# A change to a kernel

A Trainium2 kernel in Tile for eight cores. Each change is traced through the code before it is run; then its result is given, and at the end why.

## The reference

~~~python
import jax, jax.numpy as jnp
from jax import lax
import numpy as np
D_MODEL = 1024
BATCH = 1
SEQ = 256
DEPTH = 1
CHUNK = 64
MIX_W = D_MODEL
POOL_W = MIX_W // 2
CONV_W = MIX_W - POOL_W
POOL_WINDOWS = (2, 4, 8, 16)
N_POOL_GROUPS = len(POOL_WINDOWS)
POOL_GROUP_W = POOL_W // N_POOL_GROUPS
N_CONV_GROUPS = 4
CONV_K = 3
IN_PROJ_W = POOL_W + 3 * CONV_W
MEM_LEN = 256
N_XHEADS = 4
XHEAD_DIM = D_MODEL // N_XHEADS
N_EXPERTS = 32
TOP_K = 4
D_FF = D_MODEL
SWIGLU_LIMIT = 7.0
SWIGLU_ALPHA = 1.702
EXPERT_BLOCK = 256
RMS_EPS = 1e-5
kernel_name = "hybrid_pool_conv_xattn_moe_encoder"
def rmsnorm(x, g):
    xf = x.astype(jnp.float32)
    y = xf * lax.rsqrt(jnp.mean(xf * xf, axis=-1, keepdims=True) + RMS_EPS)
    return (y * g.astype(jnp.float32)).astype(x.dtype)
def pool_mixer(u, w_pool, pool_scale):
    b, s, _ = u.shape
    ug = u.reshape(b, s, N_POOL_GROUPS, POOL_GROUP_W)
    cs = jnp.cumsum(ug.astype(jnp.float32), axis=1)
    pos = jnp.arange(1, s + 1, dtype=jnp.float32)
    outs = []
    for g, w in enumerate(POOL_WINDOWS):
        c = cs[:, :, g]
        prev = jnp.pad(c, ((0, 0), (w, 0), (0, 0)))[:, :s]
        cnt = jnp.minimum(pos, float(w))[None, :, None]
        outs.append((c - prev) / cnt - ug[:, :, g].astype(jnp.float32))
    d = jnp.stack(outs, axis=2).astype(u.dtype)
    y = jnp.einsum('bsgc,gcd->bsgd', d, w_pool).reshape(b, s, POOL_W)
    return y * pool_scale
def gated_short_conv(gb, gc, v, conv_w):
    z = gc * v
    rhs = conv_w[:, None, :]
    zc = lax.conv_general_dilated(z, rhs, window_strides=(1,), padding=[(CONV_K - 1, 0)],
                                  dimension_numbers=('NWC', 'WIO', 'NWC'),
                                  feature_group_count=CONV_W)
    return gb * zc
def mem_cross_attention(hn, mn, w_q, w_k, w_v, w_o):
    b, s, _ = hn.shape
    m = mn.shape[1]
    q = (hn @ w_q).reshape(b, s, N_XHEADS, XHEAD_DIM)
    k = (mn @ w_k).reshape(b, m, N_XHEADS, XHEAD_DIM)
    v = (mn @ w_v).reshape(b, m, N_XHEADS, XHEAD_DIM)
    sc = jnp.einsum('bshd,bmhd->bhsm', q, k).astype(jnp.float32) * (XHEAD_DIM ** -0.5)
    p = jax.nn.softmax(sc, axis=-1).astype(v.dtype)
    o = jnp.einsum('bhsm,bmhd->bshd', p, v).reshape(b, s, D_MODEL)
    return o @ w_o
def routed_experts(hn, w_router, b_router, w_gate_up, b_gate_up, w_down, b_down):
    b, s, d = hn.shape
    t = b * s
    xt = hn.reshape(t, d)
    logits = xt.astype(jnp.float32) @ w_router.astype(jnp.float32) + b_router.astype(jnp.float32)
    top_val, top_idx = lax.top_k(logits, TOP_K)
    gates = jax.nn.softmax(top_val, axis=-1)
    a = t * TOP_K
    flat_e = top_idx.reshape(a).astype(jnp.int32)
    flat_tok = jnp.repeat(jnp.arange(t, dtype=jnp.int32), TOP_K)
    flat_gate = gates.reshape(a)
    order = jnp.argsort(flat_e)
    sorted_e = flat_e[order]
    counts = jnp.bincount(flat_e, length=N_EXPERTS).astype(jnp.int32)
    starts = jnp.cumsum(counts) - counts
    padded = ((counts + EXPERT_BLOCK - 1) // EXPERT_BLOCK) * EXPERT_BLOCK
    pstarts = jnp.cumsum(padded) - padded
    rank = jnp.arange(a, dtype=jnp.int32) - starts[sorted_e]
    dest = pstarts[sorted_e] + rank
    p_len = a + N_EXPERTS * EXPERT_BLOCK
    n_blocks = p_len // EXPERT_BLOCK
    tok_buf = jnp.zeros((p_len,), jnp.int32).at[dest].set(flat_tok[order])
    gate_buf = jnp.zeros((p_len,), jnp.float32).at[dest].set(flat_gate[order])
    block_start = jnp.arange(n_blocks, dtype=jnp.int32) * EXPERT_BLOCK
    block_e = jnp.clip(jnp.searchsorted(pstarts, block_start, side='right') - 1, 0, N_EXPERTS - 1).astype(jnp.int32)
    def block_step(acc, blk):
        tok, g, e = blk
        xb = xt[tok]
        gu = xb @ w_gate_up[e] + b_gate_up[e]
        x_glu = jnp.minimum(gu[:, :D_FF], SWIGLU_LIMIT)
        x_lin = jnp.clip(gu[:, D_FF:], -SWIGLU_LIMIT, SWIGLU_LIMIT)
        act = (x_lin + 1) * (x_glu * jax.nn.sigmoid(SWIGLU_ALPHA * x_glu))
        y = act @ w_down[e] + b_down[e]
        acc = acc.at[tok].add((y.astype(jnp.float32) * g[:, None]).astype(acc.dtype))
        return acc, None
    acc, _ = lax.scan(block_step, jnp.zeros_like(xt),
                      (tok_buf.reshape(n_blocks, EXPERT_BLOCK),
                       gate_buf.reshape(n_blocks, EXPERT_BLOCK), block_e))
    return acc.reshape(b, s, d)
def setup_float32(seed: int = 0) -> dict:
    key = jax.random.key(0)
    ks = jax.random.split(key, 24)
    f32 = jnp.float32
    nrm = lambda k, shape, scale: jax.random.normal(k, shape, f32) * scale
    gain = lambda k, shape: 1.0 + 0.05 * jax.random.normal(k, shape, f32)
    L = DEPTH
    return {
        "x": jax.random.normal(ks[0], (BATCH, SEQ, D_MODEL), f32),
        "mem": jax.random.normal(ks[1], (BATCH, MEM_LEN, D_MODEL), f32),
        "g_mix": gain(ks[2], (L, D_MODEL)),
        "w_in": nrm(ks[3], (L, D_MODEL, IN_PROJ_W), D_MODEL ** -0.5),
        "w_pool": nrm(ks[4], (L, N_POOL_GROUPS, POOL_GROUP_W, POOL_GROUP_W), POOL_GROUP_W ** -0.5),
        "pool_scale": 1.0 + 0.1 * jax.random.normal(ks[5], (L, POOL_W), f32),
        "conv_w": nrm(ks[6], (L, CONV_K, CONV_W), CONV_K ** -0.5),
        "w_out": nrm(ks[7], (L, MIX_W, D_MODEL), MIX_W ** -0.5),
        "g_xattn": gain(ks[8], (L, D_MODEL)),
        "g_mem": gain(ks[9], (L, D_MODEL)),
        "w_q": nrm(ks[10], (L, D_MODEL, D_MODEL), D_MODEL ** -0.5),
        "w_k": nrm(ks[11], (L, D_MODEL, D_MODEL), D_MODEL ** -0.5),
        "w_v": nrm(ks[12], (L, D_MODEL, D_MODEL), D_MODEL ** -0.5),
        "w_o": nrm(ks[13], (L, D_MODEL, D_MODEL), D_MODEL ** -0.5),
        "g_moe": gain(ks[14], (L, D_MODEL)),
        "w_router": nrm(ks[15], (L, D_MODEL, N_EXPERTS), D_MODEL ** -0.5),
        "b_router": nrm(ks[16], (L, N_EXPERTS), 0.01),
        "w_gate_up": nrm(ks[17], (L, N_EXPERTS, D_MODEL, 2 * D_FF), D_MODEL ** -0.5),
        "b_gate_up": nrm(ks[18], (L, N_EXPERTS, 2 * D_FF), 0.01),
        "w_down": nrm(ks[19], (L, N_EXPERTS, D_FF, D_MODEL), D_FF ** -0.5),
        "b_down": nrm(ks[20], (L, N_EXPERTS, D_MODEL), 0.01),
        "g_final": gain(ks[21], (D_MODEL,)),
    }
def reference_float32(x, mem, g_mix, w_in, w_pool, pool_scale, conv_w, w_out,
              g_xattn, g_mem, w_q, w_k, w_v, w_o,
              g_moe, w_router, b_router, w_gate_up, b_gate_up, w_down, b_down,
              g_final):
    h = x
    for l in range(DEPTH):
        hn = rmsnorm(h, g_mix[l])
        proj = hn @ w_in[l]
        u = proj[..., :POOL_W]
        gb = proj[..., POOL_W:POOL_W + CONV_W]
        gc = proj[..., POOL_W + CONV_W:POOL_W + 2 * CONV_W]
        v = proj[..., POOL_W + 2 * CONV_W:]
        y_pool = pool_mixer(u, w_pool[l], pool_scale[l])
        y_conv = gated_short_conv(gb, gc, v, conv_w[l])
        h = h + jnp.concatenate([y_pool, y_conv], axis=-1) @ w_out[l]
        h = h + mem_cross_attention(rmsnorm(h, g_xattn[l]), rmsnorm(mem, g_mem[l]),
                                    w_q[l], w_k[l], w_v[l], w_o[l])
        h = h + routed_experts(rmsnorm(h, g_moe[l]), w_router[l], b_router[l],
                               w_gate_up[l], b_gate_up[l], w_down[l], b_down[l])
    return rmsnorm(h, g_final)
_drawn_inputs = setup_float32
def setup_float32(seed=0):
    import zlib
    import numpy as np
    out = dict(_drawn_inputs(seed))
    spreads = {}
    factors = {'g_xattn': 3.219,
     'g_mem': 4.112,
     'b_gate_up': 35.745,
     'b_down': 40.721,
     'g_moe': 2.812,
     'b_router': 7.214}
    for name, (base, spread) in spreads.items():
        noise = np.random.default_rng([zlib.crc32(name.encode()), seed]).standard_normal(out[name].shape)
        drawn = base * np.exp(spread * noise) if base else spread * noise
        out[name] = __import__('jax').numpy.asarray(drawn.astype(out[name].dtype))
    for name, factor in factors.items():
        out[name] = (out[name] * factor).astype(out[name].dtype)
    return out
def setup_inputs():
    return {k: jnp.asarray(v).astype(jnp.bfloat16) for k, v in setup_float32(0).items()}
def reference(**inputs):
    out = reference_float32(**{k: v.astype(jnp.float32) for k, v in inputs.items()})
    return jax.tree.map(lambda v: v.astype(jnp.bfloat16), out)
~~~

## The kernel

This version passes the check below. Parts that the changes do not touch are left out, as marked.

~~~python
import concourse.bass as bass
import concourse.tile as tile
from concourse import mybir
BF = mybir.dt.bfloat16
F16 = mybir.dt.float16
F32 = mybir.dt.float32
I32 = mybir.dt.int32
ALU = mybir.AluOpType
ACTF = mybir.ActivationFunctionType
AX = mybir.AxisListType
ET = mybir.EngineType
EPS = 1e-5
CAP = 64
OV = CAP
DEPTH = 4
RING = 28
PIECES = ((0, 512), (512, 768), (768, 1024))
OUTS = tuple((c, c + 256) for c in range(0, 1024, 256))
A8 = ("core_a", "core_b", "hbm")
A4 = ("core_a", "core_b")
def input_shard_spec():
    return {
# ... lines 23 to 33 left out
def kernel(tc, ins, outs):
    nc = tc.nc
    out = outs[0]
    PE, DVE, ACT, POOL, SP = nc.tensor, nc.vector, nc.scalar, nc.gpsimd, nc.sync
    pid_sp = SP.partition_id()
    pid_v = DVE.partition_id()
    groups = [list(range(8))]
    def bc(ap, dim, n):
        a = ap.unsqueeze(dim)
        shape = list(a.shape)
        shape[dim] = n
        return a.broadcast_to(shape)
    with (
        tc.sbuf_pool(name="keep", bufs=1) as kp,
        tc.sbuf_pool(name="wk", bufs=1) as wk,
        tc.sbuf_pool(name="ring", bufs=RING) as ring,
        tc.psum_pool(name="ps", bufs=1) as ps,
        tc.manual_schedule(engines={ET.PE, ET.DVE, ET.Activation, ET.Pool}),
    ):
        def big(shape=(128, 512), dt=F32, name="big"):
            return ps.tile(list(shape), dt, name=name, tag="big", bufs=2)
        def res(shape=(128, 512), dt=F32, name="res"):
            return ps.tile(list(shape), dt, name=name, tag="res", bufs=2)
        def misc(shape=(128, 512), dt=F32, name="misc"):
            return ps.tile(list(shape), dt, name=name, tag="misc", bufs=2)
        def gu(shape=(128, 512), dt=F32, name="gu"):
            return ps.tile(list(shape), dt, name=name, tag="gu", bufs=2)
        def slot():
            return ring.tile([128, 2048], BF, name="w")
        rowi = kp.tile([128, 256], F32, name="rowi")
        coli = kp.tile([128, 1], F32, name="coli")
        pi = kp.tile([128, 1], I32, name="pi")
        veca = kp.tile([32, 128], BF, name="veca")
        vecb = kp.tile([64, 128], BF, name="vecb")
        wtab = kp.tile([128, 8], F32, name="wtab")
        negh = kp.tile([128, 2], F32, name="negh")
# ... lines 70 to 72 left out
        for tt in range(2):
            ACT.dma_start(out=x[:, tt, :], in_=ins["x"][0, tt * 128:(tt + 1) * 128, :])
        ACT.dma_start(out=vecb[32:33, :], in_=ins["pool_scale"][0:1, :])
        ACT.dma_start(out=vecb[33:36, 0:64], in_=ins["conv_w"][0])
        POOL.iota(rowi[:], [[1, 256]], base=0, channel_multiplier=0, allow_small_or_imprecise_dtypes=True)
        POOL.iota(coli[:], [[1, 1]], base=0, channel_multiplier=1, allow_small_or_imprecise_dtypes=True)
        POOL.iota(pi[:], [[1, 1]], base=0, channel_multiplier=1)
        for i in range(4):
            POOL.memset(wtab[:, 2 * i:2 * i + 2], float(2 ** (i + 1)))
        wi = slot()[:].rearrange("p (k n) -> p k n", k=8)
        w_in_v = ins["w_in"][0].rearrange("(k p) (s n) -> p k s n", p=128, s=4)
        for k2 in range(4):
            ks = slice(k2 * 2, k2 * 2 + 2)
            for kk in range(2):
                SP.dma_start(out=wi[:, k2 * 2 + kk, :].rearrange("p (s n) -> p s n", s=4),
                             in_=w_in_v[:, k2 * 2 + kk, :, bass.ds(pid_sp * 64, 64)])
        wpl = kp.tile([128, 128], BF, name="wpl")
        POOL.dma_start(out=veca[0:8, :], in_=ins["g_mix"][0].rearrange("(r c) -> r c", c=128))
        POOL.dma_start(out=wpl[0:64, :], in_=ins["w_pool"][0, 0])
        mem = slot()[:].rearrange("p (a d) -> p a d", a=2)
        for tt in range(2):
            POOL.dma_start(out=mem[:, tt, :], in_=ins["mem"][0, tt * 128:(tt + 1) * 128, :])
        POOL.dma_start(out=vecb[16:24, :], in_=ins["g_mem"][0].rearrange("(r c) -> r c", c=128))
        POOL.dma_start(out=vecb[24:32, :], in_=ins["g_moe"][0].rearrange("(r c) -> r c", c=128))
# ... lines 97 to 103 left out
        SP.dma_start(out=wvv, in_=ins["w_v"][0].rearrange("(k p) n -> p k n", p=128))
        wqq = slot()[:].rearrange("p (k n) -> p k n", k=8)
        SP.dma_start(out=wqq, in_=ins["w_q"][0].rearrange("(k p) n -> p k n", p=128))
        woo = slot()[:].rearrange("p (k n) -> p k n", k=2)
        SP.dma_start(out=woo, in_=ins["w_o"][0].rearrange("(k p) n -> p k n", p=128))
        gxa = kp.tile([128, 1024], BF, name="gxa")
        grow = kp.tile([33, 1024], BF, name="grow")
        POOL.dma_start(out=grow[0:1, :], in_=ins["g_xattn"][0:1, :])
        wr = kp.tile([128, 8, 32], BF, name="wr")
        gmr = kp.tile([128, 8], BF, name="gmr")
        POOL.dma_start(out=wr[:], in_=ins["w_router"][0].rearrange("(p k) n -> p k n", k=8))
        POOL.dma_start(out=gmr[:], in_=ins["g_moe"][0].rearrange("(p k) -> p k", k=8))
        brt = kp.tile([32, 32], BF, name="brt")
        POOL.dma_start(out=brt[:], in_=bc(ins["b_router"][0, :], 0, 32))
        bgu = kp.tile([128, 2048], BF, name="bgu")
        res_r = kp.tile([96, 1024], BF, name="res_r")
        res_l = kp.tile([96, 32], BF, name="res_l")
        gfin = kp.tile([32, 1024], BF, name="gfin")
        POOL.dma_start(out=res_r[64:96, :], in_=ins["b_down"][0])
        POOL.dma_start(out=grow[32:33, :], in_=ins["g_final"][:].unsqueeze(0))
        T1 = kp.tile([128, 8, 2, 256], BF, name="T1")
        T2 = kp.tile([128, 8, 2, 256], BF, name="T2")
        pb_ = kp.tile([128, 4096], BF, name="partb")
        rb_ = kp.tile([128, 4096], BF, name="recvb")
        ab_ = kp.tile([128, 2112], BF, name="gathb")
        part1 = pb_[:].rearrange("p (a d) -> p a d", a=2)
        recv1 = rb_[:].rearrange("p (a d) -> p a d", a=2)
        hn2a = ab_[:, 0:2048]
        part3 = pb_[:, 0:1024].bitcast(F16)
        recv3 = rb_[:, 0:1024].bitcast(F16)
        part5 = [pb_[:, 2 * a:2 * b].rearrange("p (a d) -> p a d", a=2) for a, b in PIECES]
        recv5 = [rb_[:, 2 * a:2 * b].rearrange("p (a d) -> p a d", a=2) for a, b in PIECES]
        hn3a = ab_[:, 0:2112].rearrange("p (a d) -> p a d", a=2)
        fin = [rb_[:, 2048 + 2 * a:2048 + 2 * b].rearrange("p (a d) -> p a d", a=2) for a, b in OUTS]
        recv6 = rb_[:, 0:2048].rearrange("p (a d) -> p a d", a=2)
        fin2 = [ab_[:, 2 * a:2 * b].rearrange("p (a d) -> p a d", a=2) for a, b in OUTS]
        hn2r = kp.tile([128, 2048], BF, name="hn2r")
        outs_ = hn2r[0:32, 0:1024]
        hn3s = hn2r[0:32, 0:1056]
        ident = kp.tile([128, 128], BF, name="ident")
        identf = kp.tile([128, 128], F32, name="identf")
        identh = kp.tile([128, 128], F16, name="identh")
        band = kp.tile([128, 2, 256], BF, name="band")
        inv = kp.tile([128, 256], F32, name="inv")
        pidf = kp.tile([128, 1], F32, name="pidf")
        winf = kp.tile([128, 1], F32, name="winf")
        gTa = kp.tile([128, 32], F32, name="gTa")
        gT = kp.tile([128, 64], F32, name="gT")
        sel = kp.tile([128, 2, 128], BF, name="sel")
        selx = kp.tile([128, 2, 128], BF, name="selx")
        sel3 = kp.tile([128, 128], BF, name="sel3")
        tri = kp.tile([128, 128], BF, name="tri")
        ones = kp.tile([128, 128], BF, name="ones")
        onef = kp.tile([128, 128], F32, name="onef")
        esel = kp.tile([128, 4, CAP], BF, name="esel")
        wrf = kp.tile([128, 8, 32], F32, name="wrf")
        brf = kp.tile([32, 32], F32, name="brf")
        zero = kp.tile([128, 32], BF, name="zero")
        DVE.memset(zero[:], 0.0)
        DVE.memset(ones[:], 1.0)
        DVE.memset(negh[:], -0.5)
        DVE.tensor_scalar(ident[:], rowi[:, 0:128], coli[:, 0:1], None, ALU.is_equal)
        DVE.tensor_copy(identf[:], ident[:])
        p16 = wk.tile([128, 2], I32, name="p16")
        pm16 = wk.tile([128, 2], F32, name="pm16")
        pxo = wk.tile([128, 1], F32, name="pxo")
        def sel_columns(m, c):
            for t in range(2):
                o = m[:, t, :].rearrange("p (g a t) -> p g a t", a=2, t=16)[:, :, t, :]
                DVE.tensor_scalar(o, bc(rowi[:, 0:16], 1, 4), c, None, ALU.is_equal)
        DVE.tensor_single_scalar(p16[:, 0:1], pi[:], 15, ALU.bitwise_and)
        DVE.tensor_single_scalar(p16[:, 1:2], pi[:], 31, ALU.bitwise_and)
        DVE.tensor_copy(pm16[:], p16[:])
        POOL.memset(sel[:], 0.0)
        POOL.memset(selx[:], 0.0)
        DVE.tensor_scalar(sel3[:].rearrange("p (g t) -> p g t", t=32), bc(rowi[:, 0:32], 1, 4), pm16[:, 1:2], None, ALU.is_equal)
        DVE.tensor_copy(identh[:], ident[:])
        DVE.tensor_copy(pidf[:], rowi[:, bass.ds(pid_v, 1)])
        DVE.tensor_copy(winf[:], wtab[:, bass.ds(pid_v, 1)])
        cnt = wk.tile([128, 256], F32, name="cnt", tag="kb", bufs=10)
        DVE.tensor_scalar(cnt[:, 0:128], rowi[:, 0:128], 1.0, winf[:, 0:1], ALU.add, ALU.min)
        dd = wk.tile([128, 256], F32, name="dd", tag="kb", bufs=10)
        m2 = wk.tile([128, 256], F32, name="m2", tag="kb", bufs=10)
        DVE.tensor_scalar(dd[:, 0:144], rowi[:, 0:144], coli[:, 0:1], None, ALU.subtract)
        DVE.tensor_scalar(m2[:, 0:144], dd[:, 0:144], 0.0, None, ALU.is_ge)
        DVE.scalar_tensor_tensor(m2[:, 0:144], dd[:, 0:144], winf[:, 0:1], m2[:, 0:144], ALU.is_lt, ALU.mult)
        m1 = wk.tile([128, 128], F32, name="m1", tag="kb", bufs=10)
        DVE.memset(band[:, 0, 144:256], 0.0)
        DVE.tensor_copy(band[:, 0, 128:144], m2[:, 128:144])
        def row_square(src, ss, tt):
            jk = wk.tile([128, 1024], BF, name="jk")
            ACT.activation(jk[:], src[:, tt, :], ACTF.Square, accum_out=ss[:, tt:tt + 1])
        def rows_finish(ss, name):
            ms = wk.tile([128, 2], F32, name=name + "_ms")
            POOL.tensor_scalar(ms[:], ss[:], 1.0 / 1024, EPS, ALU.mult, ALU.add)
            r = wk.tile([128, 2], F32, name=name + "_r")
            POOL.tensor_tensor(r[:], ms[:], negh[:], ALU.pow)
            return r
        def raw_transpose(src):
            pts = [(big, misc)[h % 2]((128, 2, 256), BF, name="pt") for h in range(4)]
            for kt in range(8):
                for tt in range(2):
                    PE.transpose(pts[kt % 4][:, kt // 4, tt * 128:(tt + 1) * 128], src[:, tt, kt * 128:(kt + 1) * 128], ident[:])
            return pts
        def gained(pts, gain, dst):
            for kt in range(8):
                p = pts[kt % 4][:, kt // 4, :]
                g = gain[:, kt:kt + 1]
                ACT.activation(dst[:, kt, 0, :], p, ACTF.Copy, scale=g)
                DVE.scalar_tensor_tensor(dst[:, kt, 1, :], p, g, dst[:, kt, 0, :], ALU.mult, ALU.subtract)
        def warm(n, f=misc, into=None):
            src = T1[:, 7:8, :, :].rearrange("p a h t -> p (a h t)")
            if into is None:
                pw = f(name="pwarm")
                for _ in range(n):
                    PE.matmul(pw[:], ident[:], src, start=True, stop=True)
            else:
                for _ in range(n):
                    PE.matmul(into, zero[:], src, start=False, stop=False, skip_group_check=True)
        DVE.scalar_tensor_tensor(m1[:], dd[:, 0:128], 0.0, cnt[:, 0:128], ALU.is_equal, ALU.mult)
        DVE.tensor_tensor(band[:, 0, 0:128], m2[:, 0:128], m1[:], ALU.subtract)
        def warm_early(n):
            pw = gu(name="pwarm")
            for _ in range(n):
                PE.matmul(pw[:, 0:128], ident[:], ident[:], start=True, stop=True)
# ... lines 229 to 234 left out
        xss = wk.tile([128, 2], F32, name="x_ss")
# ... lines 236 to 244 left out
        for kt in range(8):
# ... lines 246 to 253 left out
        uu = wk.tile([128, 2, 2, 64], BF, name="u")
        zg = wk.tile([128, 2, 128], F32, name="zg", tag="kb", bufs=10)
        gcs = wk.tile([128, 2, 64], F32, name="gcs")
        for tt in range(2):
            r = rx[:, tt:tt + 1]
            ACT.activation(uu[:, tt, 0, :], pin[tt][:, 0:64], ACTF.Copy, scale=r)
            DVE.scalar_tensor_tensor(uu[:, tt, 1, :], pin[tt][:, 0:64], r, uu[:, tt, 0, :], ALU.mult, ALU.subtract)
        DVE.tensor_copy(gT[:], pvb[:])
        for tt in range(2):
# ... lines 263 to 265 left out
            DVE.scalar_tensor_tensor(zg[:, tt, 0:64], pin[tt][:, 192:256], r, gcs[:, tt, :], ALU.mult, ALU.mult)
        warm(4, big)
        pd = misc((64, 256), name="pd")
        for hl in range(2):
            PE.matmul(pd[:], uu[:, 0, hl, :], band[:, 0, :], start=hl == 0, stop=False)
        for hl in range(2):
            PE.matmul(pd[:, 128:256], uu[:, 1, hl, :], band[:, 1, 128:256], start=False, stop=hl == 1)
        pz = big((128, 256), name="pz")
        for tt in range(2):
            PE.transpose(pz[:, tt * 128:(tt + 1) * 128], zg[:, tt, :], identf[:])
        d2 = wk.tile([128, 256], BF, name="d2")
        ACT.copy(d2[0:64, :], pd[:])
        DVE.tensor_tensor(d2[64:128, :], pd[:], d2[0:64, :], ALU.subtract)
        pp = misc((128, 256), name="pp")
        PE.matmul(pp[:], wpl[:], d2[:], start=True, stop=True)
        warm(4, gu)
        zc = wk.tile([64, 256], F32, name="zc", tag="kb", bufs=10)
        ACT.activation(zc[:], pz[0:64, :], ACTF.Copy, scale=gT[0:64, 35:36])
        gbT = wk.tile([64, 256], F32, name="gbT", tag="kb", bufs=10)
        ACT.copy(gbT[:], pz[64:128, :])
        ypf = wk.tile([128, 256], F32, name="ypf", tag="kb", bufs=10)
        yp = wk.tile([128, 2, 256], BF, name="yp", tag="kb", bufs=10)
        DVE.scalar_tensor_tensor(ypf[:], pp[:], gT[:, 32:33], inv[:], ALU.mult, ALU.mult)
        ACT.copy(yp[:, 0, :], ypf[:])
        DVE.scalar_tensor_tensor(zc[:, 1:256], pz[0:64, 0:255], gT[0:64, 34:35], zc[:, 1:256], ALU.mult, ALU.add)
        DVE.scalar_tensor_tensor(zc[:, 2:256], pz[0:64, 0:254], gT[0:64, 33:34], zc[:, 2:256], ALU.mult, ALU.add)
        DVE.tensor_tensor(yp[:, 1, :], ypf[:], yp[:, 0, :], ALU.subtract)
        DVE.tensor_tensor(zc[:], zc[:], gbT[:], ALU.mult)
        yc = wk.tile([128, 256], BF, name="yc")
        ACT.copy(yc[0:64, :], zc[:])
        DVE.tensor_tensor(yc[64:128, :], zc[:], yc[0:64, :], ALU.subtract)
        DVE.tensor_scalar(gT[:, 24:32], gT[:, 24:32], 32.0, None, ALU.mult)
        DVE.scalar_tensor_tensor(pxo[:], pidf[:], -16.0, coli[:], ALU.mult, ALU.add)
        sel_columns(selx, pxo[:, 0:1])
        sel_columns(sel, pm16[:, 0:1])
        pbs = []
        for tt in range(2):
            ts_ = slice(tt * 128, (tt + 1) * 128)
            for h in range(2):
                pb = (big, gu)[tt](name="pb")
                hs = slice(h * 512, (h + 1) * 512)
                PE.matmul(pb[:], yp[:, 0, ts_], wop[:, hs], start=True, stop=False)
                PE.matmul(pb[:], yp[:, 1, ts_], wop[:, hs], start=False, stop=False)
                pbs.append((pb, ts_, hs))
        for pb, ts_, hs in pbs:
            PE.matmul(pb[:], yc[:, ts_], woc[:, hs], start=False, stop=True)
        for i, (pb, ts_, hs) in enumerate(pbs):
            tt, h = i // 2, i % 2
            hi = part1[:, tt, h * 512:(h + 1) * 512]
            lo = part1[:, tt, 1024 + h * 512:1024 + (h + 1) * 512]
            ACT.copy(hi, pb[:])
            DVE.tensor_tensor(lo, pb[:], hi, ALU.subtract)
        for h in range(2):
            pgx = misc(name="pgx")
            PE.matmul(pgx[:], ones[0:1, :], grow[0:1, h * 512:(h + 1) * 512], start=True, stop=True)
            ACT.activation(gxa[:, h * 512:(h + 1) * 512], pgx[:], ACTF.Copy, scale=32.0)
        hist = []
        def load_chunk(e, i):
            t = slot()
            for a in (range(2) if (e, i) != (3, 11) else range(3)):
                o = t[:, (a % 2) * 1024:(a % 2 + 1) * 1024]
                if i < 8:
                    src = ins["w_gate_up"][0, e, i * 128:(i + 1) * 128, a * 1024:(a + 1) * 1024]
                elif e < 3:
                    src = ins["w_down"][0, e, (i - 8) * 256 + a * 128:(i - 8) * 256 + (a + 1) * 128, :]
                elif i < 10:
                    r = (i - 8) * 512 + a * 256
                    src = ins["w_down"][0, e, r:r + 256, 0:512].rearrange("(k p) d -> p k d", p=128)
                    o = o.rearrange("p (k d) -> p k d", k=2)
                else:
                    c = 512 + (i - 10) * 256
                    k0, k1 = ((0, 4), (4, 8))[a] if i == 10 else ((0, 4), (4, 6), (6, 8))[a]
                    src = ins["w_down"][0, e, k0 * 128:k1 * 128, c:c + 256].rearrange("(k p) d -> p k d", p=128)
                    o = t[:, k0 * 256:k1 * 256].rearrange("p (k d) -> p k d", k=k1 - k0)
                d = SP.dma_start(out=o, in_=src)
                if len(hist) >= DEPTH:
                    tc.add_manual_dep(d.ins, hist[-DEPTH].ins.name,
                                      mybir.DependencyInfo(mybir.DependencyClass.Sync, mybir.DependencyReason.DATA),
                                      reason="load depth")
                hist.append(d)
            return t
        A2A = "R (S t) a d -> S (R t) a d"
        AG = "R (a t) d -> S (R t) a d"
        with tc.collective(replica_groups=groups, sems=13, shared_outs=[rb_[:], ab_[:]]) as cc:
            s1, s2, s3, s4, s5, s6, s7, s8, s9, s10, s11, s12, s13 = cc.sems
            def a2a(dst, src, sem, pat=A2A, buf=None):
                n = cc.remote_dma_broadcast_einops(dst, src, remote_sem=sem, rearrange=pat, sizes={"t": 16})
                cc.wait_inc(sem, n, acquire=[(rb_ if buf is None else buf)[:]])
            def ag(dst, src, sem):
                n = cc.remote_dma_broadcast_einops(dst, src, remote_sem=sem, repeat=AG, sizes={"t": 16})
                cc.wait_inc(sem, n, acquire=[dst])
            a2a(recv1, part1, s1)
            POOL.memset(onef[:], 1.0)
            pr = [res(name="pr") for _ in range(2)]
            for h in range(2):
                for tt in range(2):
                    PE.matmul(pr[h][:], selx[:, tt, :], x[:, tt, h * 512:(h + 1) * 512], start=tt == 0, stop=False,
                              skip_group_check=True)
            mpt = raw_transpose(mem)
            mss = wk.tile([128, 2], F32, name="m_ss")
            gained(mpt, gT[:, 16:24], T2[:])
            kT = kp.tile([128, 2, 2, 256], BF, name="kT")
            vv = kp.tile([128, 2, 256], F16, name="vv")
            pks = [gu((128, 256), name="pk") for _ in range(2)]
            pvs = [big((128, 256), name="pvv") for _ in range(2)]
            for i in range(4):
                kt, hl = i // 2, i % 2
                for dt_ in range(2):
                    PE.matmul(pks[dt_][:], wkk[:, kt, dt_ * 128:(dt_ + 1) * 128], T2[:, kt, hl, :], start=i == 0, stop=False)
            row_square(mem, mss, 0)
            row_square(mem, mss, 1)
            rm = rows_finish(mss, "m")
            def rows_square(pr, n, name):
                ss = [wk.tile([128, 1], F32, name=name + "_ss%d" % h) for h in range(2)]
                for h in range(2):
                    jk = wk.tile([128, 512], BF, name="jkq", tag="kb", bufs=10)
                    ACT.activation(jk[0:n, :], pr[h][0:n, :], ACTF.Square, accum_out=ss[h][0:n, :])
                ms = wk.tile([128, 1], F32, name=name + "_ms")
                DVE.tensor_scalar(ms[0:n, :], ss[0][0:n, :], ss[1][0:n, 0:1], 1024 * EPS, ALU.add, ALU.add)
                r = wk.tile([128, 1], F32, name=name + "_r")
                POOL.tensor_tensor(r[0:n, :], ms[0:n, :], negh[0:n, 0:1], ALU.pow)
                return r
            warm(5)
            for h in range(2):
                for i in range(4):
                    tt, hl = i // 2, i % 2
                    c = hl * 1024 + h * 512
                    PE.matmul(pr[h][:], sel[:, tt, :], recv1[:, tt, c:c + 512], start=False, stop=i == 3,
                              skip_group_check=True)
            dgs = []
            for tt in range(2):
                dg = wk.tile([128, 128], F32, name="dg", bufs=2)
                DVE.tensor_scalar(dg[:], identf[:], rm[:, tt:tt + 1], None, ALU.mult)
                dgs.append(dg)
            for i in range(4, 16):
                kt, hl = i // 2, i % 2
                for dt_ in range(2):
                    PE.matmul(pks[dt_][:], wkk[:, kt, dt_ * 128:(dt_ + 1) * 128], T2[:, kt, hl, :], start=False, stop=i == 15)
            prb = misc((128, 256), name="prb")
            for tt in range(2):
                PE.matmul(prb[:, tt * 128:(tt + 1) * 128], onef[:], dgs[tt][:], start=True, stop=True)
            for mt in range(2):
                for i in range(16):
                    kt, hl = i // 2, i % 2
                    PE.matmul(pvs[mt][:], T2[:, kt, hl, mt * 128:(mt + 1) * 128], wvv[:, kt, :], start=i == 0, stop=i == 15)
            r1 = rows_square(pr, 128, "h1")
            hgt = wk.tile([128, 2, 512], F32, name="hg")
            hgs = [hgt[:, h, :] for h in range(2)]
            for h in range(2):
                hs = slice(h * 512, (h + 1) * 512)
                DVE.scalar_tensor_tensor(hgs[h], pr[h][:], r1[:, 0:1], gxa[:, hs], ALU.mult, ALU.mult)
                ACT.copy(hn2r[:, hs], hgs[h])
            for h in range(2):
                hs = slice(h * 512, (h + 1) * 512)
                DVE.tensor_tensor(hn2r[:, 1024 + h * 512:1024 + (h + 1) * 512], hgs[h], hn2r[:, hs], ALU.subtract)
            a2a(hn2a, hn2r[:], s2, "R (S t) d -> S (R t) d", ab_)
            rmb = wk.tile([128, 256], F32, name="rmb", tag="kb", bufs=10)
            DVE.tensor_copy(rmb[:], prb[:])
            kfs = []
            for dt_ in range(2):
                kf = wk.tile([128, 256], F32, name="kf", tag="kb", bufs=10)
                DVE.tensor_tensor(kf[:], pks[dt_][:], rmb[:], ALU.mult)
                ACT.copy(kT[:, dt_, 0, :], kf[:])
                kfs.append(kf)
            for mt in range(2):
                ACT.activation(vv[:, mt, :], pvs[mt][:], ACTF.Copy, scale=rm[:, mt:mt + 1])
            for dt_ in range(2):
                DVE.tensor_tensor(kT[:, dt_, 1, :], kfs[dt_][:], kT[:, dt_, 0, :], ALU.subtract)
            warm(2)
            qT = kp.tile([128, 2, 2, 128], BF, name="qT")
            hT = T1[:].rearrange("p k h t -> p (k h t)")[:, 0:2048].rearrange("p (k h t) -> p k h t", k=8, h=2)
            pqs = [gu((128, 128), name="pq") for _ in range(2)]
            for h in range(4):
                pt = (big, misc)[h % 2]((128, 2, 2, 128), BF, name="ptq")
                for k2 in range(2):
                    kt = h * 2 + k2
                    for hl in range(2):
                        PE.transpose(pt[:, k2, hl, :], hn2a[:, hl * 1024 + kt * 128:hl * 1024 + (kt + 1) * 128], ident[:])
                if h % 2 == 0:
                    DVE.tensor_copy(hT[:, 2 * h:2 * h + 2, :, :], pt[:])
                else:
                    ACT.copy(hT[:, 2 * h:2 * h + 2, :, :], pt[:])
            for i in range(16):
                kt, hl = i // 2, i % 2
                for dt_ in range(2):
                    PE.matmul(pqs[dt_][:], wqq[:, kt, dt_ * 128:(dt_ + 1) * 128], hT[:, kt, hl, :], start=i == 0, stop=i == 15)
            for dt_ in range(2):
                ACT.activation(qT[:, dt_, 0, :], pqs[dt_][:], ACTF.Copy, scale=0.0625)
                DVE.scalar_tensor_tensor(qT[:, dt_, 1, :], pqs[dt_][:], 0.0625, qT[:, dt_, 0, :], ALU.mult, ALU.subtract)
            psc = big((128, 256), name="psc")
            terms = [(dt_, a, b) for a, b in ((0, 0), (0, 1), (1, 0)) for dt_ in range(2)]
            for i, (dt_, a, b) in enumerate(terms):
                PE.matmul(psc[:], qT[:, dt_, a, :], kT[:, dt_, b, :], start=i == 0, stop=i == 5)
            nm = wk.tile([128, 1], F32, name="nm")
            sm = wk.tile([128, 1], F32, name="sm")
            rs = wk.tile([128, 1], F32, name="rs")
            DVE.tensor_reduce(nm[:], psc[:], AX.X, ALU.max, negate=True)
            pe_ = wk.tile([128, 256], F16, name="pe")
            ACT.activation(pe_[:], psc[:], ACTF.Exp, bias=nm[:, 0:1], accum_out=sm[:, 0:1])
            ppt = misc((128, 2, 128), F16, name="ppt")
            for mt in range(2):
                PE.transpose(ppt[:, mt, :], pe_[:, mt * 128:(mt + 1) * 128], identh[:])
            pT = kp.tile([128, 2, 128], F16, name="pT")
            DVE.tensor_copy(pT[:], ppt[:])
            DVE.reciprocal(rs[:], sm[:])
            po = misc((128, 2, 128), name="po")
            for dt_ in range(2):
                for mt in range(2):
                    PE.matmul(po[:, dt_, :], vv[:, mt, dt_ * 128:(dt_ + 1) * 128], pT[:, mt, :], start=mt == 0, stop=mt == 1)
            oT = wk.tile([128, 2, 128], F16, name="oT")
            DVE.tensor_copy(oT[:, 0, :], po[:, 0, :])
            ACT.copy(oT[:, 1, :], po[:, 1, :])
            for h in range(2):
                pb = (big, gu)[h](name="pb3")
                for kt in range(2):
                    PE.matmul(pb[:], oT[:, kt, :], woo[:, kt, h * 512:(h + 1) * 512], start=kt == 0, stop=kt == 1)
                o = part3[:, h * 512:(h + 1) * 512]
                if h == 0:
                    DVE.tensor_scalar(o, pb[:], rs[:, 0:1], None, ALU.mult)
                else:
                    ACT.activation(o, pb[:], ACTF.Copy, scale=rs[:, 0:1])
            a2a(recv3, part3, s3, "R (S t) d -> S (R t) d")
            POOL.tensor_scalar(tri[:], rowi[:, 0:128], coli[:, 0:1], None, ALU.is_gt)
            POOL.tensor_scalar(wrf[:], wr[:], 32.0, None, ALU.mult)
# ... lines 490 to 493 left out
            for h in range(2):
                pgf = misc(name="pgf")
                PE.matmul(pgf[:], ones[32:33, :], grow[32:33, h * 512:(h + 1) * 512], start=True, stop=True)
                DVE.tensor_scalar(gfin[:, h * 512:(h + 1) * 512], pgf[0:32, :], 32.0, None, ALU.mult)
            for e in range(4):
                DVE.tensor_scalar(esel[:, e, :], rowi[:, 0:CAP], 0.0, coli[:, 0:1], ALU.mult, ALU.add)
                DVE.tensor_scalar(esel[:, e, :], esel[:, e, :], float(e), None, ALU.is_equal)
            def bias_gate_up(e, pgu):
                for o, dst in zip((0, 1024), pgu):
                    for ft in range(8):
                        PE.matmul(dst[:, ft * CAP:(ft + 1) * CAP], bgu[:, o + ft * 128:o + (ft + 1) * 128], esel[:, e, :],
                                  start=ft == 0, stop=False, skip_group_check=True)
            warm(4, big)
            for h in range(2):
                PE.matmul(pr[h][:], sel3[:], recv3[:, h * 512:(h + 1) * 512], start=False, stop=True, skip_group_check=True)
            h2 = wk.tile([32, 1024], F32, name="h2")
# ... lines 510 to 527 left out
            lg = wk.tile([32, 32], F32, name="lg")
            DVE.scalar_tensor_tensor(lg[:], pl[:], r2[:, 0:1], brf[:], ALU.mult, ALU.add)
            m8 = wk.tile([32, 8], F32, name="m8")
            DVE.max(m8[:], lg[:])
            nm0 = wk.tile([32, 1], F32, name="nm0")
            DVE.tensor_scalar(nm0[:], m8[:, 0:1], -1.0, None, ALU.mult)
            ex = wk.tile([32, 32], F32, name="ex")
            ACT.activation(ex[:], lg[:], ACTF.Exp, bias=nm0[:, 0:1])
            em = wk.tile([32, 32], F32, name="em")
            es = wk.tile([32, 1], F32, name="es")
            DVE.scalar_tensor_tensor(em[:], lg[:], m8[:, 3:4], ex[:], ALU.is_ge, ALU.mult, accum_out=es[:])
            er = wk.tile([32, 1], F32, name="er")
# ... lines 540 to 549 left out
            myg = wk.tile([128, 2, 4], F32, name="myg")
            DVE.tensor_copy(myg[:], hn3a[:, :, bass.ds(pid_v * 4 + 1024, 4)])
            msk = wk.tile([128, 2, 4], BF, name="msk")
# ... lines 553 to 559 left out
            pos = wk.tile([128, 2, 4], F32, name="pos")
            DVE.tensor_scalar(pos[:], msk[:], -1024.0, 1024.0, ALU.mult, ALU.add)
            DVE.tensor_tensor(pos[:], pos[:], ppos[:], ALU.add)
            mska = wk.tile([128, 2, 32], BF, name="mska")
            mxf = wk.tile([128, 1], F32, name="mxf")
            mxi = wk.tile([128, 1], I32, name="mxi")
            P = wk.tile([128, 2, 4, CAP], BF, name="P", tag="kb", bufs=10)
# ... lines 567 to 586 left out
            GT = kp.tile([128, 4, 2, 128], BF, name="GT")[:]
            pG = misc((128, 4, 2, 128), BF, name="pG")
            Pgs = []
            for tt in range(2):
                Pg = wk.tile([128, 4, 2, CAP], BF, name="Pg", tag="kb", bufs=10)
# ... lines 592 to 594 left out
            def gate_transposes():
                for tt in range(2):
                    for e in range(4):
                        PE.transpose(pG[:, e, tt, :], Pgs[tt][:, e, :, :].rearrange("p a c -> p (a c)"), ident[:])
                DVE.tensor_copy(GT, pG[:])
# ... lines 600 to 604 left out
            def overflow(e):
# ... lines 606 to 612 left out
                G2 = wk.tile([hn, 2, 2, 128], BF, name="G2", tag="kb", bufs=10)
# ... lines 614 to 644 left out
                for dh in range(2):
# ... lines 646 to 655 left out
                    for b in range(2):
                        y = wk.tile([hn, 512], BF, name="ys2", tag="kb", bufs=10)
# ... lines 658 to 664 left out
            def gate_up(e):
# ... lines 666 to 678 left out
                av = act[e] = wk.tile([128, 8, CAP], BF, name="av", tag="kb", bufs=10)
# ... lines 680 to 687 left out
            def down(e):
# ... lines 689 to 695 left out
                ysb = wk.tile([128, 512], BF, name="ysb", tag="kb", bufs=10)
                DVE.tensor_scalar(ysb[:, 0:256], py[:, 0:256], 1 / 1.702, None, ALU.mult)
                ACT.activation(ysb[:, 256:512], py[:, 256:512], ACTF.Copy, scale=1 / 1.702)
                def combine():
                    if not acc:
                        acc.extend([f(name="acc") for _ in range(2)] for f in (res, big))
                    for tt in range(2):
                        for dh in range(2):
                            PE.matmul(acc[tt][dh][:], GT[dh * 64:(dh + 1) * 64, e, tt, :], ysb[dh * 64:(dh + 1) * 64, :],
                                      start=e == 0, stop=False, tile_position=(dh * 64, 0), skip_group_check=True)
                return combine
            ys3 = [wk.tile([128, 512], BF, name="ysb", tag="kb", bufs=10) for _ in PIECES]
            py3 = [None] * 3
            def last_down(i, fts):
                w, av = wts[3], act[3]
                a, b = PIECES[i]
                n = b - a
                if fts[0] == 0:
                    py3[i] = misc((128, 512), name="py")
                for ft in fts:
                    c = (ft % 2) * 64
                    rhs = w[9 + i][:, ft * 256:(ft + 1) * 256] if i else w[8 + ft // 4][:, (ft % 4) * 512:(ft % 4 + 1) * 512]
                    PE.matmul(py3[i][c:c + 64, 0:n], av[:, ft, :], rhs, start=ft < 2, stop=ft >= 6, tile_position=(0, c))
                if fts[-1] == 7:
                    ACT.activation(ys3[i][:, 0:n], py3[i][:, 0:n], ACTF.Copy, scale=1 / 1.702)
            def last_combine(i):
                a, b = PIECES[i]
                o = [acc[tt][min(i, 1)][:, a % 512:a % 512 + b - a] for tt in range(2)]
                for tt in range(2):
                    PE.matmul(o[tt], GT[:, 3, tt, :], ys3[i][:, 0:b - a], start=False, stop=True, skip_group_check=True)
                DVE.tensor_copy(part5[i][:, 0, :], o[0])
                ACT.copy(part5[i][:, 1, :], o[1])
                return cc.remote_dma_broadcast_einops(recv5[i], part5[i], remote_sem=(s5, s7, s10)[i], rearrange=A2A,
                                                      sizes={"t": 16})
# ... lines 730 to 746 left out
            sqt = wk.tile([32, 1], F32, name="sqt")
            ACT.activation(sqt[:], onef[0:32, 0:1], ACTF.Sqrt)
            def residual(i):
                a, b = PIECES[i]
                PE.matmul(prf[i][0:32, 0:b - a], res_l[:], res_r[:, a:b], start=True, stop=False, skip_group_check=True)
# ... lines 752 to 765 left out
            def final_norm(recv, waits, dst, sem):
# ... lines 767 to 769 left out
                ss = [wk.tile([32, 1], F32, name="h3_ss%d" % i) for i in range(3)]
                sab = wk.tile([32, 1], F32, name="h3_sab")
                r3 = wk.tile([32, 1], F32, name="h3_r")
                for i in range(3):
                    if waits is not None:
                        if i:
                            residual(i)
                        cc.wait_inc((s5, s7, s10)[i], waits[i], acquire=[recv5[i]])
                    for tt in range(2):
                        PE.matmul(p[i], sel[:, tt, 0:32], recv(i, tt), start=False, stop=tt == 1, skip_group_check=True)
                    jk = wk.tile([128, 512], BF, name="jkq", tag="kb", bufs=10)
# ... lines 781 to 791 left out
                for h, (a, b) in enumerate(OUTS):
                    n = cc.remote_dma_broadcast_einops(dst[h], outs_[:, a:b], remote_sem=sem[h], repeat=AG, sizes={"t": 16})
                    if sem[0] is not sem[1]:
                        cc.wait_inc(sem[h], n, acquire=[dst[h]])
                if sem[0] is sem[1]:
                    cc.wait_inc(sem[0], n * len(OUTS), acquire=list(dst))
            out_v = out[0].rearrange("(a p) d -> p a d", p=128)
            final_norm(lambda i, tt: recv5[i][:, tt, :], n5, fin, (s6, s11, s12, s13))
# ... lines 800 to 812 left out
~~~

## The check

Each version is built for the chip and then run in the instruction-level simulator with its race detector on. The run must end, and the outputs must be finite and agree with the reference within bounds. A version can fail by a data race, a semaphore race, a deadlock, NaN or inf, wrong values, a read of memory that it has not written, or a refusal by the build. The simulator fills memory that was never written with NaN and refuses most reads of bytes that still belong to an earlier tile. Tile gives a tile its slot at its first write; tiles of one tag take their slots in the order in which the code first writes them, while other ready work may be reordered; a deadlock over slots is found when the kernel is built.

## Change 1, to the kernel above

~~~diff
--- before.py
+++ after.py
@@ -5,6 +5,8 @@
 F16 = mybir.dt.float16
 F32 = mybir.dt.float32
 I32 = mybir.dt.int32
+I8 = mybir.dt.int8
+I16 = mybir.dt.int16
 ALU = mybir.AluOpType
 ACTF = mybir.ActivationFunctionType
 AX = mybir.AxisListType
@@ -12,6 +14,7 @@
 EPS = 1e-5
 CAP = 64
 OV = CAP
+U1, U2 = 2.0 ** -17, 2.0 ** -16
 DEPTH = 4
 RING = 28
 PIECES = ((0, 512), (512, 768), (768, 1024))
@@ -123,12 +126,12 @@
         POOL.dma_start(out=grow[32:33, :], in_=ins["g_final"][:].unsqueeze(0))
         T1 = kp.tile([128, 8, 2, 256], BF, name="T1")
         T2 = kp.tile([128, 8, 2, 256], BF, name="T2")
-        pb_ = kp.tile([128, 4096], BF, name="partb")
-        rb_ = kp.tile([128, 4096], BF, name="recvb")
-        ab_ = kp.tile([128, 2112], BF, name="gathb")
-        part1 = pb_[:].rearrange("p (a d) -> p a d", a=2)
-        recv1 = rb_[:].rearrange("p (a d) -> p a d", a=2)
-        hn2a = ab_[:, 0:2048]
+        pb_ = kp.tile([128, 4096], I16, name="partb")[:].bitcast(BF)
+        rb_ = kp.tile([128, 4096], I16, name="recvb")[:].bitcast(BF)
+        ab_ = kp.tile([128, 2112], I16, name="gathb")[:].bitcast(BF)
+        part1 = pb_[:, 0:3072].rearrange("p (a d) -> p a d", a=2)
+        recv1 = rb_[:, 0:3072].rearrange("p (a d) -> p a d", a=2)
+        hn2a = ab_[:, 0:1536]
         part3 = pb_[:, 0:1024].bitcast(F16)
         recv3 = rb_[:, 0:1024].bitcast(F16)
         part5 = [pb_[:, 2 * a:2 * b].rearrange("p (a d) -> p a d", a=2) for a, b in PIECES]
@@ -137,7 +140,7 @@
         fin = [rb_[:, 2048 + 2 * a:2048 + 2 * b].rearrange("p (a d) -> p a d", a=2) for a, b in OUTS]
         recv6 = rb_[:, 0:2048].rearrange("p (a d) -> p a d", a=2)
         fin2 = [ab_[:, 2 * a:2 * b].rearrange("p (a d) -> p a d", a=2) for a, b in OUTS]
-        hn2r = kp.tile([128, 2048], BF, name="hn2r")
+        hn2r = kp.tile([128, 2048], I16, name="hn2r")[:].bitcast(BF)
         outs_ = hn2r[0:32, 0:1024]
         hn3s = hn2r[0:32, 0:1056]
         ident = kp.tile([128, 128], BF, name="ident")
@@ -311,10 +314,11 @@
             PE.matmul(pb[:], yc[:, ts_], woc[:, hs], start=False, stop=True)
         for i, (pb, ts_, hs) in enumerate(pbs):
             tt, h = i // 2, i % 2
-            hi = part1[:, tt, h * 512:(h + 1) * 512]
-            lo = part1[:, tt, 1024 + h * 512:1024 + (h + 1) * 512]
+            hi = part1[:, tt, h * 512:(h + 1) * 512].bitcast(F16)
             ACT.copy(hi, pb[:])
-            DVE.tensor_tensor(lo, pb[:], hi, ALU.subtract)
+            lo = wk.tile([128, 512], BF, name="lo", tag="kb", bufs=10)
+            DVE.tensor_tensor(lo[:], pb[:], hi, ALU.subtract)
+            POOL.tensor_scalar(part1[:, tt, 1024 + h * 256:1024 + (h + 1) * 256].bitcast(I8), lo[:], 1 / U1, None, ALU.mult)
         for h in range(2):
             pgx = misc(name="pgx")
             PE.matmul(pgx[:], ones[0:1, :], grow[0:1, h * 512:(h + 1) * 512], start=True, stop=True)
@@ -346,15 +350,15 @@
             return t
         A2A = "R (S t) a d -> S (R t) a d"
         AG = "R (a t) d -> S (R t) a d"
-        with tc.collective(replica_groups=groups, sems=13, shared_outs=[rb_[:], ab_[:]]) as cc:
+        with tc.collective(replica_groups=groups, sems=13, shared_outs=[rb_, ab_]) as cc:
             s1, s2, s3, s4, s5, s6, s7, s8, s9, s10, s11, s12, s13 = cc.sems
             def a2a(dst, src, sem, pat=A2A, buf=None):
                 n = cc.remote_dma_broadcast_einops(dst, src, remote_sem=sem, rearrange=pat, sizes={"t": 16})
-                cc.wait_inc(sem, n, acquire=[(rb_ if buf is None else buf)[:]])
+                cc.wait_inc(sem, n, acquire=[rb_ if buf is None else buf])
             def ag(dst, src, sem):
                 n = cc.remote_dma_broadcast_einops(dst, src, remote_sem=sem, repeat=AG, sizes={"t": 16})
                 cc.wait_inc(sem, n, acquire=[dst])
-            a2a(recv1, part1, s1)
+            a2a(recv1.bitcast(I16), part1.bitcast(I16), s1)
             POOL.memset(onef[:], 1.0)
             pr = [res(name="pr") for _ in range(2)]
             for h in range(2):
@@ -386,12 +390,17 @@
                 POOL.tensor_tensor(r[0:n, :], ms[0:n, :], negh[0:n, 0:1], ALU.pow)
                 return r
             warm(5)
+            los = {}
             for h in range(2):
-                for i in range(4):
-                    tt, hl = i // 2, i % 2
-                    c = hl * 1024 + h * 512
-                    PE.matmul(pr[h][:], sel[:, tt, :], recv1[:, tt, c:c + 512], start=False, stop=i == 3,
-                              skip_group_check=True)
+                for tt in range(2):
+                    lo = los[h, tt] = wk.tile([128, 512], BF, name="lo", tag="kb", bufs=10)
+                    (POOL, DVE)[tt].tensor_scalar(lo[:], recv1[:, tt, 1024 + h * 256:1024 + (h + 1) * 256].bitcast(I8),
+                                                  U1, None, ALU.mult)
+            for hl in range(2):
+                for h in range(2):
+                    for tt in range(2):
+                        r = los[h, tt][:] if hl else recv1[:, tt, h * 512:(h + 1) * 512].bitcast(F16)
+                        PE.matmul(pr[h][:], sel[:, tt, :], r, start=False, stop=hl == 1 and tt == 1, skip_group_check=True)
             dgs = []
             for tt in range(2):
                 dg = wk.tile([128, 128], F32, name="dg", bufs=2)
@@ -414,11 +423,13 @@
             for h in range(2):
                 hs = slice(h * 512, (h + 1) * 512)
                 DVE.scalar_tensor_tensor(hgs[h], pr[h][:], r1[:, 0:1], gxa[:, hs], ALU.mult, ALU.mult)
-                ACT.copy(hn2r[:, hs], hgs[h])
+                ACT.copy(hn2r[:, hs].bitcast(F16), hgs[h])
             for h in range(2):
                 hs = slice(h * 512, (h + 1) * 512)
-                DVE.tensor_tensor(hn2r[:, 1024 + h * 512:1024 + (h + 1) * 512], hgs[h], hn2r[:, hs], ALU.subtract)
-            a2a(hn2a, hn2r[:], s2, "R (S t) d -> S (R t) d", ab_)
+                lo = wk.tile([128, 512], BF, name="lo", tag="kb", bufs=10)
+                DVE.tensor_tensor(lo[:], hgs[h], hn2r[:, hs].bitcast(F16), ALU.subtract)
+                POOL.tensor_scalar(hn2r[:, 1024 + h * 256:1024 + (h + 1) * 256].bitcast(I8), lo[:], 1 / U2, None, ALU.mult)
+            a2a(hn2a.bitcast(I16), hn2r[:, 0:1536].bitcast(I16), s2, "R (S t) d -> S (R t) d", ab_)
             rmb = wk.tile([128, 256], F32, name="rmb", tag="kb", bufs=10)
             DVE.tensor_copy(rmb[:], prb[:])
             kfs = []
@@ -433,22 +444,30 @@
                 DVE.tensor_tensor(kT[:, dt_, 1, :], kfs[dt_][:], kT[:, dt_, 0, :], ALU.subtract)
             warm(2)
             qT = kp.tile([128, 2, 2, 128], BF, name="qT")
-            hT = T1[:].rearrange("p k h t -> p (k h t)")[:, 0:2048].rearrange("p (k h t) -> p k h t", k=8, h=2)
+            hT = [T1[:, 4 * i:4 * i + 4, :, :].rearrange("p k h t -> p (k h t)")[:, 0:1024].bitcast(dt).rearrange("p (k t) -> p k t", k=8)
+                  for i, dt in enumerate((F16, BF))]
+            los = []
+            for h in range(2):
+                lo = wk.tile([128, 512], BF, name="lo", tag="kb", bufs=10)
+                (DVE, POOL)[h].tensor_scalar(lo[:], hn2a[:, 1024 + h * 256:1024 + (h + 1) * 256].bitcast(I8), U2, None, ALU.mult)
+                los.append(lo)
             pqs = [gu((128, 128), name="pq") for _ in range(2)]
-            for h in range(4):
-                pt = (big, misc)[h % 2]((128, 2, 2, 128), BF, name="ptq")
-                for k2 in range(2):
-                    kt = h * 2 + k2
-                    for hl in range(2):
-                        PE.transpose(pt[:, k2, hl, :], hn2a[:, hl * 1024 + kt * 128:hl * 1024 + (kt + 1) * 128], ident[:])
-                if h % 2 == 0:
-                    DVE.tensor_copy(hT[:, 2 * h:2 * h + 2, :, :], pt[:])
-                else:
-                    ACT.copy(hT[:, 2 * h:2 * h + 2, :, :], pt[:])
+            for hl in range(2):
+                for h in range(2):
+                    pt = (big, misc)[h]((128, 4, 128), (F16, BF)[hl], name="ptq")
+                    for k4 in range(4):
+                        c = slice(k4 * 128, (k4 + 1) * 128)
+                        src = los[h][:, c] if hl else hn2a[:, h * 512:(h + 1) * 512].bitcast(F16)[:, c]
+                        PE.transpose(pt[:, k4, :], src, (identh, ident)[hl][:])
+                    o = hT[hl][:, 4 * h:4 * h + 4, :]
+                    if h == 0:
+                        DVE.tensor_copy(o, pt[:])
+                    else:
+                        ACT.copy(o, pt[:])
             for i in range(16):
-                kt, hl = i // 2, i % 2
+                hl, kt = i // 8, i % 8
                 for dt_ in range(2):
-                    PE.matmul(pqs[dt_][:], wqq[:, kt, dt_ * 128:(dt_ + 1) * 128], hT[:, kt, hl, :], start=i == 0, stop=i == 15)
+                    PE.matmul(pqs[dt_][:], wqq[:, kt, dt_ * 128:(dt_ + 1) * 128], hT[hl][:, kt, :], start=i == 0, stop=i == 15)
             for dt_ in range(2):
                 ACT.activation(qT[:, dt_, 0, :], pqs[dt_][:], ACTF.Copy, scale=0.0625)
                 DVE.scalar_tensor_tensor(qT[:, dt_, 1, :], pqs[dt_][:], 0.0625, qT[:, dt_, 0, :], ALU.mult, ALU.subtract)
~~~

### Trace

1. Hunks, in order.
 - New names: dtypes `I8`, `I16`; constants `U1`=2^-17, `U2`=2^-16.
 - `pb_`, `rb_`, `ab_`, `hn2r` become I16 tiles held as BF views. `part1`/`recv1` shrink to 2x1536 columns, `hn2a` to 1536.
 - part1: fp16 high part, `lo` tile (tag "kb"), then POOL writes int8.
 - Collective: `shared_outs` and acquires take the views; the first exchange goes as I16.
 - Receive: four `los` tiles dequantised by POOL/DVE; matmuls into `pr` reordered.
 - hn2: same packing with U2, sent as I16 [128,1536] on s2.
 - Query: `hT` becomes two views of T1; two `los`; four `ptq` regrouped; query matmul order changed.

2. Layout. `part1` is 128 x 2 x 1536 two-byte words. For h=0 the fp16 part fills 0:512 and for h=1 512:1024. The int8 part fills words 1024:1280 and 1280:1536, and `.bitcast(I8)` turns 256 words into 512 bytes, matching `lo` of 512 columns. All 1536 words are written for tt=0 and 1. `hn2r` uses the same split, so `hn2r[:, 0:1536]` is fully written before the send; words 1536:2048 are not sent. Receivers slice at the same places. No unwritten byte travels.

3. Do other users of the four buffers break, since they are now views? `part3`, `recv3`, `part5`, `hn3a`, `fin`, `outs_`, `hn3s` index them with `[:, ...]` or rows, which a view accepts, and widths 4096, 4096, 2112 and 2048 are unchanged. Bytes per partition are unchanged too. `acquire=[rb_ ...]` covers the same whole buffer as before, so the first reads of `recv1` follow the wait.

4. Legality by engine. `ACT.copy(hi, pb[:])` reads PSUM and writes SBUF fp16. `DVE.tensor_tensor(lo[:], pb[:], hi, ...)` has one PSUM input. `POOL.tensor_scalar(... lo[:] ...)` reads and writes SBUF only, which the Trainium skill requires of GpSimd on its PSUM page. The later `lo` takes `hgs[h]` and `hn2r`, both SBUF starting at partition 0, so the cross-quadrant hazard does not arise. An int8 operand may start at any byte.

5. Matmul dtypes. Is bf16 stationary with fp16 moving allowed? `sel3[:]` (BF) with `recv3` (F16) already appears as an operand pair, and `oT` (F16) with `woo` (BF) too, so the form is one that this kernel builds and runs. Transposes: fp16 source, `identh`, fp16 PSUM output, as with `ppt`; the lo half uses BF, `ident`, BF. Each `ptq` is 4x128x2 = 1024 bytes, under one 2 KiB bank, with unit step and even runs, the form in which each transposed element lands at its own address.

6. `pr` accumulation. Each `pr[h]` starts with `selx`, tt=0, start=True. New order: hl=0: h0 tt0, h0 tt1, h1 tt0, h1 tt1; hl=1 likewise. All use start=False, with stop only at the last for each h. `pr[0]` and `pr[1]` are separate tiles, hence separate banks, so interleaving clears no bits of the other group. Eight terms as before. `pqs`: i=0 starts (hl 0, kt 0), i=15 stops (hl 1, kt 7); `hT[hl][:, kt, :]` covers all 16. The two `pqs` are separate gu tiles as before.

7. T1 overlay. `hT[0]` lies in T1 kt 0..3, first 1024 of 2048 words, so kt 0 and 1; `hT[1]` lies in kt 4 and 5. Each is viewed as 8x128. Question: does `warm` read foreign bits? It reads `T1[:, 7:8, :, :]`, which neither view touches. The writes at h=0 fill kt 0:4 and at h=1 fill 4:8 of each view, so every read is preceded by its write.

8. "kb" slots, ten. First writes in order: cnt, dd, m2, m1, zg, zc, gbT, ypf, yp, lo x4 (10..13), los x4 (14..17), jkq x2, lo x2, rmb, kf x2, los x2. lo 11 to 13 need three early setup tiles, whose shown readers precede on DVE; part of cnt's use for `inv` is left out. The four los need four more of the tiles before lo released: m1, zg, zc and gbT are read by `band`, the `pz` transposes and the `yc` work, all earlier. jkq needs two more: ypf and yp are read by DVE/ACT and the `pb` matmuls. Tiles 20 and 21 need lo 10 and 11, read by POOL before the first send. rmb to kf reuse lo 12, 13 and los 14; the last los reuse 15 and 16, read by the `pr` matmuls. No slot waits on a later instruction. Size: 1024 bytes each, equal to zg or yp.

9. Engine order and waiting. POOL: four quantisations, send s1, `onef`, `rm` pow, two dequantisations, `r1` pow, two quantisations, send s2, one dequantisation. DVE waits for s1 at `los[h,1]`, after its own four `lo` writes and `gained`; what s1 needs lies before it on every core. `rm` comes before POOL's wait. PE's `pr` matmuls need `los`, which need neither `dgs` nor later PE work. Then `r1` needs `pr`, and s2 needs `r1`. No cycle.

10. Cross-core overwrite. Remote `recv3` writes rb_ 0:1024. A peer sends `part3` only after its `hn2a` arrived from every core; each core sends that only after `r1`, which needs both `pr` halves and so every read of `recv1`, including POOL/DVE reads behind `los`. Remote `hn3a` writes ab_; it follows s3, and each core's `part3` follows `pqs`, hence all `hn2a` reads. Both close through data. The wait counts use the returned `n`, on unchanged semaphores, once each.

11. Number range. fp16 half-spacing is 2^-11 in [1,2), 2^-10 in [2,4), 2^-9 in [4,8). With U1 the int8 reaches about 2^-10, so |pb| below 2 gives at most 64 units and below 4 at most 128. A partial over 128 channels with weights near 1/32 has spread near 0.35 times y, so above 4 is rare. With U2, |hn2| below 4 gives 64 and below 8 gives 128; values scale by g_xattn near 3.2, so about one in a hundred exceeds 8 and can reach 256 units. Does this overflow spoil the result? The Trainium skill does not say whether the conversion clips or wraps. Clipping leaves at most about 2^-9, wrapping about 2^-8, on a value above 8: about 5e-4 relative.

12. Effect of that error. About 12 such elements per row change q by some 2.5e-4 and a score by about 1e-3. The probabilities and `part3` are already fp16, so this is comparable to existing noise. The remaining danger is a router choice flipping at a near tie among 256 tokens; possible, not shown. Residuals in BF and rounding to a unit cost at most about 2^-17 or 2^-16, small. Dequantised int8 times a power of two is exact in BF.

13. Weighing. No ordering, space or legality fault appears. The riskiest new access is the POOL/DVE int8 read of `recv1` and `hn2a`, closed by the acquire over the whole buffer and by the data chain of step 10. The residual risk is int8 overflow in hn2, limited by step 11, then the builder's handling of bitcast views as shared outputs. The forecast is a pass.

Verdict before the run: it passes the check (chance of passing: 79 in 100).

### Result

The version passed the check.

## Why change 1 passed

A near version produced NaN or inf:

~~~text
concourse.bass_interp.WorkerFailure: Worker process crashed during simulation: 2 (exit code 1), 6 (exit code 1), 7 (exit code 1)
Worker 2 raised bass_rust.NonfiniteError: partb_178 has 559 nan elements, 1.1372884114583335%
(The other workers' errors are in this exception's `raised`, and on stderr.)
~~~

From that version to this one:

~~~diff
--- before.py
+++ after.py
@@ -7,4 +7,5 @@
 I32 = mybir.dt.int32
 I8 = mybir.dt.int8
+I16 = mybir.dt.int16
 ALU = mybir.AluOpType
 ACTF = mybir.ActivationFunctionType
@@ -126,7 +127,7 @@
         T1 = kp.tile([128, 8, 2, 256], BF, name="T1")
         T2 = kp.tile([128, 8, 2, 256], BF, name="T2")
-        pb_ = kp.tile([128, 4096], BF, name="partb")
-        rb_ = kp.tile([128, 4096], BF, name="recvb")
-        ab_ = kp.tile([128, 2112], BF, name="gathb")
+        pb_ = kp.tile([128, 4096], I16, name="partb")[:].bitcast(BF)
+        rb_ = kp.tile([128, 4096], I16, name="recvb")[:].bitcast(BF)
+        ab_ = kp.tile([128, 2112], I16, name="gathb")[:].bitcast(BF)
         part1 = pb_[:, 0:3072].rearrange("p (a d) -> p a d", a=2)
         recv1 = rb_[:, 0:3072].rearrange("p (a d) -> p a d", a=2)
@@ -140,5 +141,5 @@
         recv6 = rb_[:, 0:2048].rearrange("p (a d) -> p a d", a=2)
         fin2 = [ab_[:, 2 * a:2 * b].rearrange("p (a d) -> p a d", a=2) for a, b in OUTS]
-        hn2r = kp.tile([128, 2048], BF, name="hn2r")
+        hn2r = kp.tile([128, 2048], I16, name="hn2r")[:].bitcast(BF)
         outs_ = hn2r[0:32, 0:1024]
         hn3s = hn2r[0:32, 0:1056]
@@ -350,13 +351,13 @@
         A2A = "R (S t) a d -> S (R t) a d"
         AG = "R (a t) d -> S (R t) a d"
-        with tc.collective(replica_groups=groups, sems=13, shared_outs=[rb_[:], ab_[:]]) as cc:
+        with tc.collective(replica_groups=groups, sems=13, shared_outs=[rb_, ab_]) as cc:
             s1, s2, s3, s4, s5, s6, s7, s8, s9, s10, s11, s12, s13 = cc.sems
             def a2a(dst, src, sem, pat=A2A, buf=None):
                 n = cc.remote_dma_broadcast_einops(dst, src, remote_sem=sem, rearrange=pat, sizes={"t": 16})
-                cc.wait_inc(sem, n, acquire=[(rb_ if buf is None else buf)[:]])
+                cc.wait_inc(sem, n, acquire=[rb_ if buf is None else buf])
             def ag(dst, src, sem):
                 n = cc.remote_dma_broadcast_einops(dst, src, remote_sem=sem, repeat=AG, sizes={"t": 16})
                 cc.wait_inc(sem, n, acquire=[dst])
-            a2a(recv1, part1, s1)
+            a2a(recv1.bitcast(I16), part1.bitcast(I16), s1)
             POOL.memset(onef[:], 1.0)
             pr = [res(name="pr") for _ in range(2)]
@@ -429,5 +430,5 @@
                 DVE.tensor_tensor(lo[:], hgs[h], hn2r[:, hs].bitcast(F16), ALU.subtract)
                 POOL.tensor_scalar(hn2r[:, 1024 + h * 256:1024 + (h + 1) * 256].bitcast(I8), lo[:], 1 / U2, None, ALU.mult)
-            a2a(hn2a, hn2r[:, 0:1536], s2, "R (S t) d -> S (R t) d", ab_)
+            a2a(hn2a.bitcast(I16), hn2r[:, 0:1536].bitcast(I16), s2, "R (S t) d -> S (R t) d", ab_)
             rmb = wk.tile([128, 256], F32, name="rmb", tag="kb", bufs=10)
             DVE.tensor_copy(rmb[:], prb[:])
~~~

The easiest place to break is the packed payload. `part1` now holds fp16 words followed by words made of two int8 residuals, and the send must not interpret the residual words as bf16. A residual byte of -1 (0xFF) above a negative byte makes a word such as 0xFF9C, which read as bf16 is a NaN although both int8 values are good.

The near version declared `partb` as `BF` and sent `part1` in that dtype. Its message names `partb_178` with 559 nan elements, 1.1372884%. That share gives 49152 elements, exactly one 16-partition slice of 2 x 1536 words, while a slice of `part3` has 16384 elements and a slice of `part5` 16384 or 8192, so the flagged data is one receiver's part of the first exchange. Finite fp16 words cannot look like bf16 NaN, since a high byte of 0x7F or 0xFF would already be NaN in fp16.

The passing version declares the storage `I16` and sends `part1.bitcast(I16)` into `recv1.bitcast(I16)`, where no pattern is a NaN; `hn2r` and `hn2a` get the same treatment. Arithmetic sees only the `F16` or `I8` view. The rule that non-finite data fails comes from the check, and its dependence on the dtype of the view through which the bytes are read from the simulator's source; the message and the differing lines agree with it. A copy without a cast should carry the bytes unchanged; the near version on a chip was not run.

The trace in hindsight. The forecast was right. Steps 2, 8 and 10 carried it: every sent word is written, the ten "kb" slots are reused only after earlier readers, and each overwrite by a peer follows the local reads through data.

The trace never asked why the buffers became I16. Step 3 tested only widths, view indexing and what the acquire covers, and step 13 named the int8 read as the riskiest access, so the NaN pattern in a bf16 send went unexamined.

The pass shows that for these inputs neither int8 overflow nor a flipped router choice, the doubts of steps 11 and 12, took the outputs outside the bounds; it does not show whether the conversion clips or wraps. It settles step 13's doubt about bitcast views as shared outputs. Step 8's use of cnt for `inv` rested on left-out lines.

To carry over. When a change packs narrow integers or mixed formats into a buffer that is then sent, check the dtype of the view through which the send reads it, whatever the buffer's declared dtype: through a float view valid packed bytes can read as NaN and fail the simulator's finiteness check.
